# Hybrid layer: gated linear attention, sliding-window attention, state-space scan and MLP

A Trainium2 kernel in Tile, and a series of changes to it. Each change is traced through the code, then its result is given.

The kernel normalises 1024 rows and 16 meta rows, transposes them on TensorE and stores them as a high and a low part in the eight `hh` and eight `hl` tiles, 1040 columns each. Projections (`tm`, `fm`) multiply those tiles with split weights in the three `acc` banks, while `gla`, `swa` and `ssd` run one after another with bank pools of their own. The generators `zgen` and `ggen` are stepped by `zfill` and `fill` to place the gate projections among the branches, and their results go to the DRAM tiles `zd` and `gated`. After the branches, `branch` merges their outputs, and the output projection, the MLP and the final norm follow. The waits for data come from the tracked reads and writes of tiles, and a slot is reused only after the last reader of its earlier tile.

## The inputs

The reference program's inputs, by name, type and shape:

~~~text
x: float32 [1, 1024, 1024]
meta_tokens: float32 [16, 1024]
norm_mix: float32 [1, 1024]
w_in: float32 [1, 1024, 12592]
b_gate: float32 [1, 3072]
gla_w_gate_up: float32 [1, 16, 512]
gla_b_gate_up: float32 [1, 512]
gla_norm: float32 [1, 256]
swa_sinks: float32 [1, 16]
ssd_conv_w: float32 [1, 4, 3072]
ssd_conv_b: float32 [1, 3072]
ssd_dt_bias: float32 [1, 32]
ssd_A_log: float32 [1, 32]
ssd_D: float32 [1, 32]
ssd_norm: float32 [1, 2048]
w_branch_gla: float32 [1, 1024, 1024]
w_branch_swa: float32 [1, 1024, 1024]
w_branch_ssd: float32 [1, 2048, 1024]
w_out: float32 [1, 1024, 1024]
norm_mlp: float32 [1, 1024]
w_mlp_in: float32 [1, 1024, 4096]
w_mlp_out: float32 [1, 4096, 1024]
final_norm: float32 [1024]
~~~

## The kernel

This version passes the check below. Parts that the changes do not touch are left out, as marked.

~~~python
from contextlib import ExitStack
import concourse.bass as bass
import concourse.tile as tile
from concourse import mybir
from concourse.masks import make_identity
from concourse._compat import with_exitstack
F32 = mybir.dt.float32
F32R = mybir.dt.float32r
U32 = mybir.dt.uint32
AF = mybir.ActivationFunctionType
ALU = mybir.AluOpType
PSUM = bass.MemoryType.PSUM
DRAM = bass.MemoryType.DRAM
P = 128
D = 1024
KD = D // P
SEQ = 1024
NM = 16
T = NM + SEQ
NT = SEQ // P
EPS = 1e-6
GQ, GK, GV, GR, GLR = 0, 512, 1024, 2048, 3072
SQ, SK, SV = 3088, 4112, 4240
MZ, MX, MDT, GATE = 4368, 6416, 9488, 9520
MB, MC = MX + 2048, MX + 2560
PIECES = ((0, 346), (346, 346), (692, 348))
CONV_PIECES = ((0, 346), (342, 350), (688, 352))
HALVES = ((NM, 512), (NM + 512, 512))
NEG = -1e38
ZA = 2
FG, FS, FE = (1, 1, 1, 0), (1, 0, 1, 1), (1, 1, 1, 1)
HP = 600
def up(ap, axis, shape):
    return ap.unsqueeze(axis).broadcast_to(shape)
@with_exitstack
def hybrid_layer_kernel(ctx, tc, x, meta_tokens, norm_mix, w_in, b_gate, gla_w_gate_up, gla_b_gate_up,
                        gla_norm, swa_sinks, ssd_conv_w, ssd_conv_b, ssd_dt_bias, ssd_A_log, ssd_D, ssd_norm,
                        w_branch_gla, w_branch_swa, w_branch_ssd, w_out, norm_mlp, w_mlp_in, w_mlp_out,
                        final_norm, out):
    nc = tc.nc
    sub, add, mult, amax, amin = ALU.subtract, ALU.add, ALU.mult, ALU.max, ALU.min
    x2d = x[0]
    w_in2 = w_in[0]
    w_in_v = w_in2.rearrange("(k p) c -> p k c", p=P)
    out2d = out[0]
    const = ctx.enter_context(tc.tile_pool(name="const", bufs=1))
    wp = ctx.enter_context(tc.tile_pool(name="wp", bufs=2))
    dram = ctx.enter_context(tc.tile_pool(name="dram", bufs=1, space=DRAM))
    p1 = ctx.enter_context(ExitStack())
    acc = p1.enter_context(tc.tile_pool(name="acc", bufs=3, space=PSUM))
    sm = ctx.enter_context(tc.tile_pool(name="sm", bufs=4))
    def acc_tile():
        return acc.tile([P, 512], F32, tag="acc", name="acc_ps")
    def bank(pool, tag, bufs):
        return pool.tile([P, 512], F32, tag=tag, name=f"ps_{tag}", bufs=bufs)
    def bank_pool(name):
        return tc.tile_pool(name=name, bufs=1, space=PSUM, reuse_waits="tile")
    ident = const.tile([P, P], F32, name="ident")
    make_identity(nc, ident)
    mhalf = const.tile([P, 8], F32, name="mhalf")
    nc.gpsimd.memset(mhalf, -0.5)
    causal = const.tile([P, P], F32, name="causal")
    nc.gpsimd.memset(causal, 1.0)
    nc.gpsimd.affine_select(out=causal, in_=causal, pattern=[[1, P]], compare_op=ALU.is_ge, fill=0.0,
                            base=0, channel_multiplier=-1)
    causal_u = causal.bitcast(U32)
    def rstd_of(ss, n, name, rows=P, cols=1):
        ms = sm.tile([P, 8], F32, tag="ms", name="ms")
        nc.vector.tensor_scalar(ms[:rows, :cols], ss, 1.0 / n, EPS, op0=mult, op1=add)
        rs = sm.tile([P, 8], F32, tag="rs", name=name)
        nc.gpsimd.tensor_tensor(rs[:rows, :cols], ms[:rows, :cols], mhalf[:rows, :cols], ALU.pow)
        return rs[:rows, :cols]
    vec_src = ((norm_mix, 8), (norm_mlp, 8), (gla_norm, 2), (ssd_norm, 16), (b_gate, 24),
               (gla_b_gate_up, 4), (ssd_conv_b, 24))
    NV = sum(n for _, n in vec_src)
    vecs = const.tile([P, NV], F32, name="vecs")
    cw = const.tile([P, 4, 24], F32, name="cw")
    with tc.tile_pool(name="ld", bufs=1) as ld, bank_pool("bld") as bk:
        rows = ld.tile([P, P], F32, name="vrows")
        r0 = 0
        for src, n in vec_src:
            nc.scalar.dma_start(rows[r0:r0 + n, :], src[0].rearrange("(k p) -> k p", p=P))
            r0 += n
        ps = bank(bk, "a", 2)
        nc.tensor.transpose(out=ps[:, :NV], in_=rows[:NV, :], identity=ident[:NV, :NV])
        nc.vector.tensor_copy(vecs, ps[:, :NV])
        rows2 = ld.tile([P, P], F32, name="vrows2")
        nc.scalar.dma_start(rows2[:96, :], ssd_conv_w[0].rearrange("j (k p) -> (j k) p", p=P))
        ps = bank(bk, "a", 2)
        nc.tensor.transpose(out=ps[:, :96], in_=rows2[:96, :], identity=ident[:96, :96])
        nc.vector.tensor_copy(cw.rearrange("p j k -> p (j k)"), ps[:, :96])
    offs = {}
    r0 = 0
    for nm, (_, n) in zip(("nmix", "nmlp", "ngla", "nssd", "bgate", "bgk", "cb"), vec_src):
        offs[nm] = r0
        r0 += n
    def vec(nm, i):
        return vecs[:, offs[nm] + i:offs[nm] + i + 1]
    ogla = [dram.tile([2, P, SEQ], F32R, name=f"ogla{i}") for i in range(8)]
    oswa = dram.tile([2, D, SEQ], F32R, name="oswa")
    ossd = [dram.tile([2, 512, SEQ], F32R, name=f"ossd{g}") for g in range(4)]
    gated = [dram.tile([P, SEQ], F32, name=f"gate{i}") for i in range(24)]
    zd = [dram.tile([SEQ, 512], F32, name=f"zd{i}") for i in range(4)]
    acs_d = dram.tile([32, SEQ], F32, name="acs_d")
    dec_d = dram.tile([32, NT], F32, name="dec_d")
    def w_split(loads, cols, scales=None):
        raw = wp.tile([P, 2048], F32, tag="raw", name="w_raw")
        loads(raw)
        hi = wp.tile([P, 2048], F32R, tag="whi", name="w_hi")
        lo = wp.tile([P, 2048], F32R, tag="wlo", name="w_lo")
        if scales is not None:
            n = cols // len(scales)
            for i, sc in enumerate(scales):
                c = slice(i * n, (i + 1) * n)
                nc.scalar.activation(hi[:, c], raw[:, c], AF.Copy, scale=sc)
                nc.vector.scalar_tensor_tensor(out=lo[:, c], in0=raw[:, c], scalar=sc, in1=hi[:, c].bitcast(F32),
                                               op0=mult, op1=sub)
            return hi, lo
        h = cols // 2
        for c in (slice(0, h), slice(h, cols)):
            nc.scalar.copy(hi[:, c], raw[:, c])
            nc.vector.tensor_tensor(lo[:, c], raw[:, c], hi[:, c].bitcast(F32), sub)
        return hi, lo
    def w_cols(view, ranges, scales=None):
        tot = sum(n for _, n in ranges)
        def loads(raw):
            rv = raw[:, :KD * tot].rearrange("p (k c) -> p k c", k=KD)
            o = 0
            for c, n in ranges:
                nc.sync.dma_start(rv[:, :, o:o + n], view[:, :, c:c + n])
                o += n
        hi, lo = w_split(loads, KD * tot, scales)
        return (hi[:, :KD * tot].rearrange("p (k c) -> p k c", k=KD),
                lo[:, :KD * tot].rearrange("p (k c) -> p k c", k=KD))
    def mm3(ps, pairs):
        n = len(pairs)
        for i, (lh, ll, rh, rl) in enumerate(pairs):
            nc.tensor.matmul(ps, lhsT=lh, rhs=rh, start=(i == 0), stop=False)
            nc.tensor.matmul(ps, lhsT=lh, rhs=rl, start=False, stop=False)
            nc.tensor.matmul(ps, lhsT=ll, rhs=rh, start=False, stop=(i == n - 1))
    def evac_split(hi, lo, ps, scale):
        nc.scalar.activation(hi, ps, AF.Copy, scale=scale)
        nc.vector.scalar_tensor_tensor(out=lo, in0=ps, scalar=scale, in1=hi.bitcast(F32), op0=mult, op1=sub)
    with p1:
        hp = p1.enter_context(tc.tile_pool(name="hp", bufs=1, side="right"))
        fp = p1.enter_context(tc.tile_pool(name="fp", bufs=2, side="right"))
        hh = [hp.tile([P, T], F32R, name=f"hh{k}") for k in range(KD)]
        hl = [hp.tile([P, T], F32R, name=f"hl{k}") for k in range(KD)]
        def fm(w, off, width, pieces, evac):
            whi, wlo = w
            for c0, n in pieces:
                ps = acc_tile()
                mm3(ps[:width, :n], [(whi[:, k, off:off + width], wlo[:, k, off:off + width],
                                      hh[k][:, c0:c0 + n], hl[k][:, c0:c0 + n]) for k in range(KD)])
                evac(ps[:width, :n], c0, n)
        def tm(w, off, width, c0, n):
            whi, wlo = w
            ps = acc_tile()
            o = ps[:n, :width]
            for k in range(KD):
                h_h, h_l = hh[k][:, c0:c0 + n], hl[k][:, c0:c0 + n]
                nc.tensor.matmul(o, lhsT=h_h, rhs=whi[:, k, off:off + width], start=(k == 0), stop=False)
                nc.tensor.matmul(o, lhsT=h_h, rhs=wlo[:, k, off:off + width], start=False, stop=False)
                nc.tensor.matmul(o, lhsT=h_l, rhs=whi[:, k, off:off + width], start=False, stop=(k == KD - 1))
            return o
        def zgen(g):
            for i in range(2):
                w = w_cols(w_in_v, ((MZ + g * 512 + i * 256, 256),))
                for t in range(NT):
                    st = fp.tile([P, 256], F32, tag="zs", name="zst")
                    nc.scalar.activation(st, tm(w, 0, 256, NM + t * P, P), AF.Silu)
                    nc.sync.dma_start(zd[g][t * P:(t + 1) * P, i * 256:(i + 1) * 256], st)
                    yield
        def ggen():
            for i in range(12):
                w = w_cols(w_in_v, ((GATE + i * 256, 256),))
                for j in range(2):
                    for piece in HALVES:
                        def ev(ps, c0, n, ct=2 * i + j):
                            st = fp.tile([P, 512], F32, tag="gs", name="gst")
                            nc.scalar.activation(st, ps, AF.Identity, bias=vec("bgate", ct))
                            nc.sync.dma_start(gated[ct][:, c0 - NM:c0 - NM + n], st)
                        fm(w, j * P, P, (piece,), ev)
                yield
        zfillers = [zgen(g) for g in range(4)]
        gfiller = ggen()
        def run(it, n):
            for _ in range(n):
                if next(it, 0) == 0:
                    return
        def zfill(n, g=0):
            run(zfillers[g], n)
        def fill(n):
            run(gfiller, n)
        with tc.tile_pool(name="n1", bufs=4) as n1, bank_pool("bn1") as bk:
            def norm_rows(src, rows, nm):
                xt = n1.tile([P, D], F32, tag="xt", name="xt")
                nc.sync.dma_start(xt[:rows], src)
                h = n1.tile([P, D], F32, tag="h", name="h", bufs=6)
                ss = sm.tile([P, 1], F32, tag="ss", name="ss")
                nc.scalar.activation(h[:rows], xt[:rows], AF.Square, accum_out=ss[:rows])
                rs = rstd_of(ss[:rows], D, "rs1", rows)
                nc.vector.tensor_scalar(h[:rows], xt[:rows], rs, None, op0=mult)
                return h
            def half(b):
                hs = [norm_rows(x2d[t * P:(t + 1) * P, :], P, t) for t in range(4 * b, 4 * b + 4)]
                c0, n = HALVES[b]
                for k in range(KD):
                    ps = bank(bk, "a", 5)
                    for t in range(4):
                        nc.tensor.transpose(out=ps[:, t * P:(t + 1) * P], in_=hs[t][:, k * P:(k + 1) * P],
                                            identity=ident)
                    evac_split(hh[k][:, c0:c0 + n], hl[k][:, c0:c0 + n], ps, vec("nmix", k))
            hm = norm_rows(meta_tokens, NM, "m")
            half(0)
            zfill(4)
            for k in range(KD):
                ps = bank(bk, "a", 5)
                nc.tensor.transpose(out=ps[:, :NM], in_=hm[:NM, k * P:(k + 1) * P], identity=ident[:NM, :NM])
                evac_split(hh[k][:, :NM], hl[k][:, :NM], ps[:, :NM], vec("nmix", k))
            half(1)
            zfill(ZA)
        def gla():
            gc = es.enter_context(tc.tile_pool(name="gc", bufs=1, reuse_waits="tile"))
            gp = es.enter_context(tc.tile_pool(name="gp", bufs=1, reuse_waits="tile"))
            bk = es.enter_context(bank_pool("bgla"))
            wup = gc.tile([16, 512], F32, name="wup")
            nc.scalar.dma_start(wup, gla_w_gate_up[0])
            reset = gc.tile([P, T], F32, name="reset")
# ... lines 230 to 233 left out
            for i in range(3):
                a = gc.tile([P, P], F32, name=f"at{i}")
                nc.gpsimd.memset(a, 0.0)
                ats.append(a)
            for h in range(4):
                z = gp.tile([P, T], F32, tag="z", name="z")
                az = gp.tile([P, T], F32, tag="az", name="az")
                for c0, n in PIECES:
                    ps = bank(bk, "S", 1)
                    nc.tensor.matmul(ps[:, :n], lhsT=wup[:, h * P:(h + 1) * P], rhs=lrT[0:16, c0:c0 + n],
                                     start=True, stop=True)
                    nc.scalar.activation(az[:, c0:c0 + n], ps[:, :n], AF.Abs, bias=vec("bgk", h))
                    nc.vector.tensor_scalar(z[:, c0:c0 + n], ps[:, :n], vec("bgk", h), 0.0, op0=add, op1=amin)
                nc.scalar.activation(az, az, AF.Exp, scale=-1.0)
                nc.scalar.activation(az, az, AF.Ln, bias=1.0)
                nc.vector.tensor_tensor(z, z, az, sub)
                G = gp.tile([P, T], F32, tag="G", name="G")
# ... lines 251 to 253 left out
                s8 = [P, 8, 64]
                gle = up(Gr[:, :, 0, 63], 2, s8)
                glo = up(Gr[:, :, 1, 63], 2, s8)
                s16 = 1.0 / 16.0
                eg = gp.tile([P, SEQ], F32, tag="az", name="eg")
                nc.scalar.activation(eg, G[:, NM:], AF.Exp, scale=s16)
                kst = gp.tile([P, 8, 2, 64], F32, tag="kst", name="kst")
                kx = gp.tile([P, 8, 2, 64], F32, tag="kx", name="kx")
                ka = gp.tile([P, 8, 64], F32, tag="ka", name="ka")
                km = gp.tile([P, NM], F32, tag="km", name="km")
# ... lines 264 to 273 left out
                dab = gp.tile([P, 8], F32, tag="dab", name="dab")
# ... lines 275 to 277 left out
                vm = gp.tile([NM, 256], F32, tag="vm", name="vm")
                nc.scalar.copy(vm, tm(wv, 0, 256, 0, NM))
                for t in range(NT):
                    vtt = gp.tile([P, 256], F32, tag="vt", name="vt", bufs=8)
# ... lines 282 to 285 left out
                for t in range(NT):
                    rtt = gp.tile([P, 256], F32, tag="rt", name="rt", bufs=8)
# ... lines 288 to 290 left out
                kT = gp.tile([P, T], F32, tag="z", name="kT")
                def ek(ps, c0, n):
                    nc.scalar.copy(kT[:, c0:c0 + n], ps)
# ... lines 294 to 299 left out
                qd = gp.tile([P, SEQ], F32, tag="qd", name="qd")
                def eq(ps, c0, n):
                    nc.vector.scalar_tensor_tensor(out=qd[:, c0 - NM:c0 - NM + n], in0=ps, scalar=float(P) ** -0.5,
                                                   in1=eg[:, c0 - NM:c0 - NM + n], op0=mult, op1=mult)
                fm(wqk, P, P, HALVES, eq)
                qdr = qd.rearrange("p (a b t) -> p a b t", b=2, t=64)
                qx = gp.tile([P, 8, 2, 64], F32, tag="qx", name="qx")
                nc.gpsimd.tensor_copy(qx[:, :, 0, :], qdr[:, :, 0, :])
                nc.vector.tensor_tensor(qx[:, :, 1, :], qdr[:, :, 1, :], up(egr[:, :, 0, 63], 2, s8), mult)
                ktm = gp.tile([P, 8, P], F32, tag="ktm", name="ktm")
                for b in range(2):
                    ps = bank(bk, "tr", 1)
                    for i in range(4):
                        nc.tensor.transpose(out=ps[:, i * P:(i + 1) * P],
                                            in_=kst[:, 4 * b + i].rearrange("p b t -> p (b t)"), identity=ident)
                    nc.scalar.copy(ktm[:, 4 * b:4 * b + 4, :].rearrange("p a t -> p (a t)"), ps)
                kmt = gp.tile([NM, P], F32, tag="kmt", name="kmt")
# ... lines 317 to 324 left out
                S = gp.tile([P, 256], F32, tag="S", name="S", bufs=2)
                nc.vector.tensor_copy(S, ps[:, :256])
                ogs = []
                for p in range(8):
# ... lines 329 to 341 left out
                    if p < 7:
                        psS = bank(bk, "S", 1)
                        nc.tensor.matmul(psS[:, :256], lhsT=ktm[:, p, :], rhs=vt[p], start=True, stop=True)
                        S2 = gp.tile([P, 256], F32, tag="S", name="S", bufs=2)
                        nc.vector.scalar_tensor_tensor(out=S2, in0=S, scalar=dab[:, p:p + 1], in1=psS[:, :256],
                                                       op0=mult, op1=add)
                        S = S2
                    og = gp.tile([P, 256], F32, tag="og", name="og", bufs=5)
                    ss = sm.tile([P, 1], F32, tag="ss", name="gss")
# ... lines 351 to 354 left out
                    if p % 4 == 3:
                        for c in range(2):
# ... lines 357 to 360 left out
                            st = gp.tile([P, 2, 512], F32R, tag="st", name="gst", bufs=2)
# ... lines 362 to 365 left out
        def swa():
            sc = es.enter_context(tc.tile_pool(name="sc", bufs=1, reuse_waits="tile"))
            sp = es.enter_context(tc.tile_pool(name="sp", bufs=2, reuse_waits="tile"))
            bk = es.enter_context(bank_pool("bswa"))
            sinks = sc.tile([P, 16], F32, name="sinks")
            nc.scalar.dma_start(sinks, swa_sinks[0].partition_broadcast(P))
            m1 = sc.tile([P, 256], F32, name="m1")
            m0 = sc.tile([P, 144], F32, name="m0")
            nc.gpsimd.memset(m1, 0.0)
            nc.gpsimd.memset(m0, 0.0)
            def sel(ap, n, base, cm, step):
                nc.gpsimd.affine_select(out=ap, in_=ap, pattern=[[step, n]], compare_op=ALU.is_ge, fill=NEG,
                                        base=base, channel_multiplier=cm)
# ... lines 379 to 383 left out
            kT = sp.tile([P, T], F32, tag="pe", name="skT")
            vT = sp.tile([P, T], F32, tag="pe", name="svT")
# ... lines 386 to 388 left out
            for s in range(2):
                src, oth = slice(64 * s, 64 * s + 64), slice(64 - 64 * s, 128 - 64 * s)
                kh = sc.tile([P, T], F32R, name=f"kh{s}")
                kl = sc.tile([P, T], F32R, name=f"kl{s}")
# ... lines 393 to 397 left out
            vv = [sc.tile([P, NT, P], F32R, name=f"vv{s}") for s in range(2)]
            vvm = [sc.tile([NM, P], F32R, name=f"vvm{s}") for s in range(2)]
            def vsplit(dst, ps, s):
                nc.scalar.copy(dst[..., 0:64], ps[..., 64 * s:64 * s + 64])
                nc.vector.tensor_tensor(dst[..., 64:128], ps[..., 64 * s:64 * s + 64], dst[..., 0:64].bitcast(F32), sub)
# ... lines 403 to 414 left out
            for s in range(2):
                kh, kl = kk[s]
                for jg in range(2):
                    h0 = 8 * s + 4 * jg
                    w = w_cols(w_in_v, ((SQ + h0 * 64, 256),))
                    qq = [sp.tile([P, SEQ], F32R, tag="qq", name="qq", bufs=6) for _ in range(4)]
                    for j in range(2):
                        def ev(ps, c0, n, j=j):
                            c = slice(c0 - NM, c0 - NM + n)
                            q0, q1 = qq[2 * j][:, c], qq[2 * j + 1][:, c]
                            nc.scalar.activation(q0[0:64], ps[0:64], AF.Copy, scale=0.125)
                            nc.scalar.activation(q1[64:128], ps[64:128], AF.Copy, scale=0.125)
                            nc.vector.scalar_tensor_tensor(out=q0[64:128], in0=ps[0:64], scalar=0.125,
                                                           in1=q0[0:64].bitcast(F32), op0=mult, op1=sub)
                            nc.vector.scalar_tensor_tensor(out=q1[0:64], in0=ps[64:128], scalar=0.125,
                                                           in1=q1[64:128].bitcast(F32), op0=mult, op1=sub)
# ... lines 431 to 435 left out
        def swa_block(sp, bk, sinks, m0, m1, kh, kl, vv, vvm, qq, h0, b):
# ... lines 437 to 441 left out
            pe = sp.tile([P, 4, 256], F32, tag="pe", name="pe")
            mxs = sp.tile([P, 4], F32, tag="mxs", name="mxs")
            zs = sp.tile([P, 4], F32, tag="zs", name="zs")
# ... lines 445 to 455 left out
            es_ = sp.tile([P, 4], F32, tag="es", name="es")
# ... lines 457 to 464 left out
            nc.gpsimd.tensor_tensor(pe[:, :, :nk], pe[:, :, :nk], up(zs, 2, [P, 4, nk]), mult)
            pso = bank(bk, "o", 1)
            for ip, (k0, n, v) in enumerate(parts):
                pst = bank(bk, "tr", 2)
                for j in range(4):
                    nc.tensor.transpose(out=pst[:n, j * P:(j + 1) * P], in_=pe[:, j, k0:k0 + n], identity=ident)
                pT = sp.tile([P, 2, 512], F32R, tag="pT", name="pT", bufs=3)
                nc.scalar.copy(pT[:n, 0, :], pst[:n])
# ... lines 473 to 476 left out
            t = sp.tile([64, 512], F32, tag="ot", name="ot")
            nc.scalar.copy(t, pso[64:128])
            nc.vector.tensor_tensor(t, pso[0:64], t, add)
            st = sp.tile([64, 2, 512], F32R, tag="st", name="sst", bufs=1)
# ... lines 481 to 486 left out
        def ssd(g):
            CH = 512
            zfill(1000, g)
            BF = ep.tile([P, T], F32, tag="BF", name="BF")
            CF = ep.tile([P, T], F32, tag="CF", name="CF")
            BT = ep.tile([P, NT + 1, P], F32, tag="BT", name="BT")
            xT = ep.tile([P, NT + 1, CH], F32, tag="xT", name="xT")
            def conv(w, off, ct, dst):
                def ev(ps, c0, n):
                    lead = 4 if c0 else 0
                    d0, m = c0 + lead, n - lead
                    nc.scalar.activation(dst[:, d0:d0 + m], ps[:, lead:], AF.Identity, scale=cw[:, 3, ct:ct + 1],
                                         bias=vec("cb", ct))
                    for j in range(2, -1, -1):
                        sh = 3 - j
                        o = 0 if lead else sh
                        d = dst[:, d0 + o:d0 + m]
                        nc.vector.scalar_tensor_tensor(out=d, in0=ps[:, lead + o - sh:n - sh], scalar=cw[:, j, ct:ct + 1],
                                                       in1=d, op0=mult, op1=add)
                    nc.scalar.activation(dst[:, d0:d0 + m], dst[:, d0:d0 + m], AF.Silu)
                fm(w, off, P, CONV_PIECES, ev)
            def to_tm(src, dst, c0):
                ps = bank(bk, "tr", 2)
                nc.tensor.transpose(out=ps[:NM, :P], in_=src[:, 0:NM], identity=ident)
                nc.vector.tensor_copy(dst[:NM, NT, c0:c0 + P], ps[:NM, :P])
                for b in range(2):
                    ps = bank(bk, "tr", 2)
                    for i in range(4):
                        t = 4 * b + i
                        nc.tensor.transpose(out=ps[:, i * P:(i + 1) * P], in_=src[:, NM + t * P:NM + (t + 1) * P],
                                            identity=ident)
                    nc.scalar.copy(dst[:, 4 * b:4 * b + 4, c0:c0 + P], ps.rearrange("p (a t) -> p a t", a=4))
            for i in range(2):
                w = w_cols(w_in_v, ((MX + g * CH + i * 256, 256),))
                for j in range(2):
                    xF = ep.tile([P, T], F32, tag="xF", name="xF", bufs=2)
# ... lines 523 to 529 left out
            def r3(ap):
                return ap.rearrange("p (h c) -> p h c", h=8)
            def tcol(t, a, rows=P):
                return up(tms[:rows, t, a * 32 + 8 * g:a * 32 + 8 * g + 8], 2, [rows, 8, 64])
            cb = ep.tile([P, NT, P], F32, tag="cb", name="cb")
            for b in range(2):
                ps = bank(bk, "tr", 2)
                for i in range(4):
                    cs = slice(NM + (4 * b + i) * P, NM + (4 * b + i + 1) * P)
                    nc.tensor.matmul(ps[:, i * P:(i + 1) * P], lhsT=BF[:, cs], rhs=CF[:, cs], start=True, stop=True)
                nc.vector.tensor_tensor(cb[:, 4 * b:4 * b + 4, :], ps.rearrange("p (a t) -> p a t", a=4),
                                        up(causal, 1, [P, 4, P]), mult)
            xe = ep.tile([P, CH], F32, tag="xe", name="xe", bufs=2)
            nc.vector.tensor_tensor(r3(xe[:NM]), r3(xT[:NM, NT, :]), tcol(NT, 3, NM), mult)
            ps = bank(bk, "y", 3)
            nc.tensor.matmul(ps, lhsT=BT[:NM, NT, :], rhs=xe[:NM], start=True, stop=True)
            S = ep.tile([P, CH], F32, tag="S", name="S", bufs=2)
            nc.vector.tensor_copy(S, ps)
            fill(FE[g])
            with tc.high_priority(offset=HP):
                for c in range(NT):
                    cs = slice(NM + c * P, NM + (c + 1) * P)
                    ab = ep.tile([P, 8, P], F32, tag="ab", name="ab", bufs=2)
                    nc.sync.dma_start(ab, acs_d[8 * g:8 * g + 8, c * P:(c + 1) * P].partition_broadcast(P))
                    zt = ep.tile([P, CH], F32, tag="zt", name="zt", bufs=2)
                    nc.sync.dma_start(zt, zd[g][c * P:(c + 1) * P, :])
                    nc.gpsimd.tensor_tensor(ab, ab, up(tms[:, c, 32 + 8 * g:40 + 8 * g], 2, [P, 8, P]), sub)
                    nc.vector.tensor_scalar(ab, ab, 0.0, None, op0=amin)
                    nc.scalar.activation(ab, ab, AF.Exp)
                    nc.vector.tensor_tensor(ab, ab, up(cb[:, c, :], 1, [P, 8, P]), mult)
                    xd = ep.tile([P, CH], F32, tag="xd", name="xd", bufs=2)
                    nc.vector.tensor_tensor(r3(xd), r3(xT[:, c, :]), tcol(c, 0), mult)
                    psD = bank(bk, "y", 3)
                    for h in range(8):
                        nc.tensor.matmul(psD[:, h * 64:(h + 1) * 64], lhsT=ab[:, h, :], rhs=xd[:, h * 64:(h + 1) * 64],
                                         start=True, stop=True)
                    psY = bank(bk, "y", 3)
                    nc.tensor.matmul(psY, lhsT=CF[:, cs], rhs=S, start=True, stop=True)
                    y = ep.tile([P, CH], F32, tag="y", name="y", bufs=2)
                    nc.gpsimd.tensor_tensor(r3(y), r3(xT[:, c, :]), up(db[:, 8 * g:8 * g + 8], 2, s3), mult)
                    t2 = ep.tile([P, CH], F32, tag="t2", name="t2", bufs=1)
                    nc.vector.tensor_tensor(r3(t2), r3(psY), tcol(c, 2), mult)
                    nc.vector.tensor_tensor(y, y, psD, add)
                    nc.vector.tensor_tensor(y, y, t2, add)
                    if c < NT - 1:
                        xe = ep.tile([P, CH], F32, tag="xe", name="xe", bufs=2)
                        nc.gpsimd.tensor_tensor(r3(xe), r3(xT[:, c, :]), tcol(c, 3), mult)
                        psS = bank(bk, "y", 3)
                        nc.tensor.matmul(psS, lhsT=BT[:, c, :], rhs=xe, start=True, stop=True)
                        S2 = ep.tile([P, CH], F32, tag="S", name="S", bufs=2)
                        nc.gpsimd.tensor_tensor(r3(S2), r3(S), up(decb[:, 8 * g:8 * g + 8, c], 2, s3), mult)
                        nc.vector.tensor_tensor(S2, S2, psS, add)
                        S = S2
                    nc.vector.tensor_tensor(y, y, zt, mult)
                    ss = sm.tile([P, 1], F32, tag="ss", name="yss")
                    nc.scalar.activation(zt, y, AF.Square, accum_out=ss)
                    rs = rstd_of(ss, CH, "yrs")
                    nc.scalar.activation(y, y, AF.Copy, scale=rs)
                    ps = bank(bk, "tr", 2)
                    for i in range(4):
                        nc.tensor.transpose(out=ps[:, i * P:(i + 1) * P], in_=y[:, i * P:(i + 1) * P], identity=ident)
                    st = ep.tile([P, 2, CH], F32R, tag="st", name="yst", bufs=2)
                    nc.scalar.copy(st[:, 0, :], ps)
# ... lines 593 to 597 left out
        lrT = es.enter_context(tc.tile_pool(name="gl", bufs=1)).tile([16, T], F32, name="lrT")
        tms = hp.tile([P, NT + 1, P], F32, name="tms")
        with tc.tile_pool(name="dtp", bufs=1, reuse_waits="tile") as dp, bank_pool("bdt") as bk:
            def loads(raw):
                rv = raw[:, :KD * 64].rearrange("p (k c) -> p k c", k=KD)
                nc.gpsimd.memset(rv[:, :, 16:32], 0.0)
                nc.sync.dma_start(rv[:, :, 0:16], w_in_v[:, :, GLR:GLR + 16])
                nc.sync.dma_start(rv[:, :, 32:64], w_in_v[:, :, MDT:MDT + 32])
            hi, lo = w_split(loads, KD * 64)
            w = (hi[:, :KD * 64].rearrange("p (k c) -> p k c", k=KD), lo[:, :KD * 64].rearrange("p (k c) -> p k c", k=KD))
            dtb = dp.tile([64, 1], F32, name="dtb")
            nc.scalar.dma_start(dtb[32:64, :], ssd_dt_bias[0].unsqueeze(1))
            an = dp.tile([64, 1], F32, name="an")
            nc.scalar.dma_start(an[32:64, :], ssd_A_log[0].unsqueeze(1))
            r = slice(32, 64)
            nc.scalar.activation(an[r], an[r], AF.Exp)
            nc.vector.tensor_scalar(an[r], an[r], -1.0, None, op0=mult)
            e = dp.tile([64, T], F32, name="dte")
            dt = dp.tile([64, T], F32, name="dt")
            def ev(ps, c0, n):
                nc.scalar.copy(lrT[:, c0:c0 + n], ps[0:16])
                nc.scalar.activation(e[r, c0:c0 + n], ps[r], AF.Abs, bias=dtb[r])
                nc.vector.tensor_scalar(dt[r, c0:c0 + n], ps[r], dtb[r], 0.0, op0=add, op1=amax)
            fm(w, 0, 64, PIECES, ev)
            wv_ = dp.tile([64, T], F32, name="dtw")
            ln = dp.tile([64, T], F32, name="dtl")
            nc.scalar.activation(e[r], e[r], AF.Exp, scale=-1.0)
            nc.vector.tensor_scalar(wv_[r], e[r], 1.0, None, op0=add)
            nc.scalar.activation(ln[r], wv_[r], AF.Ln)
            nc.vector.tensor_tensor(dt[r], dt[r], ln[r], add)
            nc.vector.tensor_scalar(ln[r], wv_[r], -1.0, None, op0=add)
            nc.vector.tensor_tensor(e[r], e[r], ln[r], sub)
            nc.vector.reciprocal(wv_[r], wv_[r])
            nc.vector.tensor_tensor(e[r], e[r], wv_[r], mult)
            nc.vector.tensor_tensor(dt[r], dt[r], e[r], add)
            stk = dp.tile([P, T], F32, name="stk")
            nc.vector.tensor_scalar(ln[r], dt[r], an[r], None, op0=mult)
            rst = dp.tile([64, T], F32, name="rst")
            nc.gpsimd.memset(rst[r], 1.0)
# ... lines 637 to 642 left out
            nc.vector.tensor_tensor(wv_[r, NM:].rearrange("p (c t) -> p c t", t=P),
                                    sr[:, :, P - 1:P].broadcast_to([32, NT, P]), sr, sub)
            nc.vector.tensor_scalar(wv_[r, 0:NM], stk[r, 0:NM], stk[r, NM - 1:NM], -1.0, op0=sub, op1=mult)
            nc.scalar.activation(wv_[r], wv_[r], AF.Exp)
            nc.vector.tensor_tensor(stk[96:128], dt[r], wv_[r], mult)
            for t in range(NT + 1):
                ps = bank(bk, "tr", 4)
                c0, n = (NM + t * P, P) if t < NT else (0, NM)
                nc.tensor.transpose(out=ps[:n, :P], in_=stk[:, c0:c0 + n], identity=ident)
                nc.vector.tensor_copy(tms[:n, t, :], ps[:n, :P])
            nc.sync.dma_start(acs_d, stk[r, NM:])
            nc.sync.dma_start(dec_d.unsqueeze(2), stk[64:96, NM:].rearrange("p (c t) -> p c t", t=P)[:, :, P - 1:P])
        zfill(1000)
        decb = hp.tile([P, 32, NT], F32, name="decb")
        nc.sync.dma_start(decb, dec_d.partition_broadcast(P))
        db = hp.tile([P, 32], F32, name="db")
        nc.scalar.dma_start(db, ssd_D[0].partition_broadcast(P))
        with es:
            gla()
        with ExitStack() as es:
            swa()
        with tc.tile_pool(name="ep", bufs=1, reuse_waits="tile") as ep, bank_pool("bssd") as bk:
            for g in range(4):
                ssd(g)
        fill(1000)
    with ExitStack() as p2:
        op = p2.enter_context(tc.tile_pool(name="op", bufs=24, reuse_waits="tile"))
        mp = p2.enter_context(tc.tile_pool(name="mp", bufs=8, reuse_waits="tile"))
        tp = p2.enter_context(tc.tile_pool(name="tp", bufs=2, reuse_waits="tile"))
        pp = p2.enter_context(tc.tile_pool(name="pp", bufs=8, space=PSUM, reuse_waits="tile"))
        def ps_tile():
            return pp.tile([P, 512], F32, tag="pp", name="pp_ps")
        def hl_tile():
            return op.tile([P, 2, 512], F32R, tag="o", name="o")
        merged = [mp.tile([P, SEQ], F32, tag="m", name=f"mg{i}") for i in range(8)]
        def mm6(ps, w, j, xs, k, n):
            for t, st, sp_ in ((0, True, False), (1, False, True)):
                lh = w[t][:, k, j * P:(j + 1) * P]
                for b in range(2):
                    nc.tensor.matmul(ps[b], lhsT=lh, rhs=xs[b][:, 0, :], start=(st and k == 0),
                                     stop=(sp_ and k == n - 1))
                    if t == 0:
                        nc.tensor.matmul(ps[b], lhsT=lh, rhs=xs[b][:, 1, :], start=False, stop=False)
        def branch(src, br, wv, first, scales=None):
            o = []
            for k in range(KD):
                row = []
                for b in range(2):
                    t = hl_tile()
                    nc.gpsimd.dma_start(t, src[k].rearrange("s p t -> p s t")[:, :, b * 512:(b + 1) * 512])
                    row.append(t)
                o.append(row)
            for i in range(4):
# ... lines 696 to 700 left out
                for j in range(2):
                    ct = 2 * i + j
                    for b in range(2):
                        g = tp.tile([P, 512], F32, tag="g", name="g", bufs=4)
# ... lines 705 to 712 left out
        def kview(w):
            return w.rearrange("(k p) c -> p k c", p=P)
        branch(ogla, 0, kview(w_branch_gla[0]), True)
        branch([oswa[:, k * P:(k + 1) * P, :] for k in range(KD)], 1, kview(w_branch_swa[0]), False)
        for q in range(2):
# ... lines 718 to 728 left out
        for t in range(NT):
            xt = mp.tile([P, D], F32, tag="m", name=f"x2_{t}")
            nc.sync.dma_start(xt, x2d[t * P:(t + 1) * P, :])
            x2.append(xt)
        fnb = tp.tile([P, D], F32, name="fnb", bufs=1)
        nc.sync.dma_start(fnb, final_norm.partition_broadcast(P))
        def tm2(ps, lhs, rhs):
            n = len(lhs)
            for i in range(n):
                x, (rh, rl) = lhs[i], rhs[i]
                nc.tensor.matmul(ps, lhsT=x[:, 0], rhs=rh, start=(i == 0), stop=False)
                nc.tensor.matmul(ps, lhsT=x[:, 0], rhs=rl, start=False, stop=False)
                nc.tensor.matmul(ps, lhsT=x[:, 1], rhs=rh, start=False, stop=(i == n - 1))
        wout_v = kview(w_out[0])
        for i in range(4):
            w = w_cols(wout_v, ((i * 256, 256),))
            for t in range(NT):
                ps = ps_tile()
                b, ts = t // 4, slice((t % 4) * P, (t % 4 + 1) * P)
# ... lines 748 to 751 left out
        def row_rstd(t, sq):
            ss = sm.tile([P, 1], F32, tag="ss", name="ss2")
            nc.scalar.activation(sq, x2[t], AF.Square, accum_out=ss)
            return rstd_of(ss, D, "rs2")
        h2 = []
        for b in range(2):
            hs = []
            for t in range(4 * b, 4 * b + 4):
                h = tp.tile([P, D], F32, tag="h2", name="h2", bufs=4)
                rs = row_rstd(t, h)
                nc.vector.tensor_scalar(h, x2[t], rs, None, op0=mult)
                hs.append(h)
            for k in range(KD):
                ps = ps_tile()
                for t in range(4):
                    nc.tensor.transpose(out=ps[:, t * P:(t + 1) * P], in_=hs[t][:, k * P:(k + 1) * P], identity=ident)
                t = hl_tile()
                evac_split(t[:, 0, :], t[:, 1, :], ps, vec("nmlp", k))
                h2.append(t)
        wmi_v = kview(w_mlp_in[0])
        NB = 16
        for blk in range(NB):
            w = w_cols(wmi_v, ((blk * 256, 256),))
            hid = []
            for j in range(2):
                for b in range(2):
# ... lines 778 to 780 left out
                    rl = tp.tile([P, 512], F32, tag="g", name="rl", bufs=4)
# ... lines 782 to 787 left out
            def loads(raw, blk=blk):
                nc.sync.dma_start(raw.rearrange("p (k c) -> p k c", k=2), kview(w_mlp_out[0][blk * 256:(blk + 1) * 256, :]))
            wo = w_split(loads, 2048)
            for t in range(NT):
# ... lines 792 to 799 left out
                if blk == NB - 1:
                    y = tp.tile([P, D], F32, tag="h2", name="yout", bufs=4)
# ... lines 802 to 804 left out
_INS = ['x', 'meta_tokens', 'norm_mix', 'w_in', 'b_gate', 'gla_w_gate_up', 'gla_b_gate_up', 'gla_norm',
        'swa_sinks', 'ssd_conv_w', 'ssd_conv_b', 'ssd_dt_bias', 'ssd_A_log', 'ssd_D', 'ssd_norm',
        'w_branch_gla', 'w_branch_swa', 'w_branch_ssd', 'w_out', 'norm_mlp', 'w_mlp_in', 'w_mlp_out',
        'final_norm']
_OUTS = [((1, 1024, 1024), 'float32')]
def kernel(**inputs):
    import numpy as _np
    import concourse.bacc as _bacc
    import concourse.tile as _tile
    from concourse import mybir as _mybir
    from concourse.bass_utils import run_bass_kernel_spmd as _run
    nc = _bacc.Bacc("TRN2", target_bir_lowering=False, num_devices=1)
    arrays, args = {}, []
    for name in _INS:
        a = _np.ascontiguousarray(inputs[name])
        arrays[f"in_{name}_dram"] = a
        args.append(nc.dram_tensor(f"in_{name}_dram", a.shape, _mybir.dt.from_np(a.dtype), kind="ExternalInput").ap())
    for i, (shape, dtype) in enumerate(_OUTS):
        dt = _mybir.dt.from_np(_np.dtype(dtype))
        args.append(nc.dram_tensor(f"out_{i}_dram", shape, dt, kind="ExternalOutput").ap())
    with _tile.TileContext(nc) as tc:
        hybrid_layer_kernel(tc, *args)
    r = _run(nc, [arrays], core_ids=[0])
    got = tuple(r.results[0][f"out_{i}_dram"] for i in range(len(_OUTS)))
    return got[0]
~~~

## The check

Each version is built for the chip and then run in the instruction-level simulator with its race detector on. The run must end, and the outputs must be finite and agree with the reference within bounds. A version can fail by a data race (a PSUM bank conflict among them), a semaphore race, a deadlock, NaN or inf, wrong values, a read of memory that it has not written, or a refusal by the build. The simulator fills memory that was never written with NaN and refuses most reads of bytes that still belong to an earlier tile. Tile gives a tile its slot at its first write; tiles of one tag take their slots in the order in which the code first writes them, while other ready work may be reordered; a deadlock over slots is found when the kernel is built.

## Change 1, to the kernel above

~~~diff
--- before.py
+++ after.py
@@ -28,7 +28,7 @@
 HALVES = ((NM, 512), (NM + 512, 512))
 NEG = -1e38
 ZA = 2
-FG, FS, FE = (1, 1, 1, 0), (1, 0, 1, 1), (1, 1, 1, 1)
+FG, FS, FE, FA = (1, 1, 1, 0), (1, 0, 1, 1), (1, 1, 1, 1), (0, 1)
 HP = 600
 def up(ap, axis, shape):
     return ap.unsqueeze(axis).broadcast_to(shape)
@@ -192,10 +192,12 @@
             run(zfillers[g], n)
         def fill(n):
             run(gfiller, n)
-        with tc.tile_pool(name="n1", bufs=4) as n1, bank_pool("bn1") as bk:
-            def norm_rows(src, rows, nm):
+        with tc.tile_pool(name="n1", bufs=9, reuse_waits="tile") as n1, bank_pool("bn1") as bk:
+            def load_rows(src, rows):
                 xt = n1.tile([P, D], F32, tag="xt", name="xt")
                 nc.sync.dma_start(xt[:rows], src)
+                return xt
+            def norm_rows(xt, rows):
                 h = n1.tile([P, D], F32, tag="h", name="h", bufs=6)
                 ss = sm.tile([P, 1], F32, tag="ss", name="ss")
                 nc.scalar.activation(h[:rows], xt[:rows], AF.Square, accum_out=ss[:rows])
@@ -203,7 +205,7 @@
                 nc.vector.tensor_scalar(h[:rows], xt[:rows], rs, None, op0=mult)
                 return h
             def half(b):
-                hs = [norm_rows(x2d[t * P:(t + 1) * P, :], P, t) for t in range(4 * b, 4 * b + 4)]
+                hs = [norm_rows(xts[t], P) for t in range(4 * b, 4 * b + 4)]
                 c0, n = HALVES[b]
                 for k in range(KD):
                     ps = bank(bk, "a", 5)
@@ -211,14 +213,29 @@
                         nc.tensor.transpose(out=ps[:, t * P:(t + 1) * P], in_=hs[t][:, k * P:(k + 1) * P],
                                             identity=ident)
                     evac_split(hh[k][:, c0:c0 + n], hl[k][:, c0:c0 + n], ps, vec("nmix", k))
-            hm = norm_rows(meta_tokens, NM, "m")
+            xts = [load_rows(x2d[t * P:(t + 1) * P, :], P) for t in range(4)]
+            rows = n1.tile([P, P], F32, name="vrows", bufs=1)
+            r0 = 0
+            for src, n in vec_src:
+                nc.scalar.dma_start(rows[r0:r0 + n, :], src[0].rearrange("(k p) -> k p", p=P))
+                r0 += n
+            ps = bank(bk, "a", 5)
+            nc.tensor.transpose(out=ps[:, :NV], in_=rows[:NV, :], identity=ident[:NV, :NV])
+            nc.vector.tensor_copy(vecs, ps[:, :NV])
+            rows2 = n1.tile([P, P], F32, name="vrows2", bufs=1)
+            nc.scalar.dma_start(rows2[:96, :], ssd_conv_w[0].rearrange("j (k p) -> (j k) p", p=P))
+            ps = bank(bk, "a", 5)
+            nc.tensor.transpose(out=ps[:, :96], in_=rows2[:96, :], identity=ident[:96, :96])
+            nc.vector.tensor_copy(cw.rearrange("p j k -> p (j k)"), ps[:, :96])
             half(0)
             zfill(4)
+            xts += [load_rows(x2d[t * P:(t + 1) * P, :], P) for t in range(4, NT)]
+            half(1)
+            hm = norm_rows(load_rows(meta_tokens, NM), NM)
             for k in range(KD):
                 ps = bank(bk, "a", 5)
                 nc.tensor.transpose(out=ps[:, :NM], in_=hm[:NM, k * P:(k + 1) * P], identity=ident[:NM, :NM])
                 evac_split(hh[k][:, :NM], hl[k][:, :NM], ps[:, :NM], vec("nmix", k))
-            half(1)
             zfill(ZA)
         def gla():
             gc = es.enter_context(tc.tile_pool(name="gc", bufs=1, reuse_waits="tile"))
@@ -554,9 +571,9 @@
                     zt = ep.tile([P, CH], F32, tag="zt", name="zt", bufs=2)
                     nc.sync.dma_start(zt, zd[g][c * P:(c + 1) * P, :])
                     nc.gpsimd.tensor_tensor(ab, ab, up(tms[:, c, 32 + 8 * g:40 + 8 * g], 2, [P, 8, P]), sub)
-                    nc.vector.tensor_scalar(ab, ab, 0.0, None, op0=amin)
                     nc.scalar.activation(ab, ab, AF.Exp)
-                    nc.vector.tensor_tensor(ab, ab, up(cb[:, c, :], 1, [P, 8, P]), mult)
+                    nc.vector.scalar_tensor_tensor(out=ab, in0=ab, scalar=1.0, in1=up(cb[:, c, :], 1, [P, 8, P]),
+                                                   op0=amin, op1=mult)
                     xd = ep.tile([P, CH], F32, tag="xd", name="xd", bufs=2)
                     nc.vector.tensor_tensor(r3(xd), r3(xT[:, c, :]), tcol(c, 0), mult)
                     psD = bank(bk, "y", 3)
@@ -822,7 +839,7 @@
     for i, (shape, dtype) in enumerate(_OUTS):
         dt = _mybir.dt.from_np(_np.dtype(dtype))
         args.append(nc.dram_tensor(f"out_{i}_dram", shape, dt, kind="ExternalOutput").ap())
-    with _tile.TileContext(nc) as tc:
+    with _tile.TileContext(nc, schedule_with_timeline_sim=True) as tc:
         hybrid_layer_kernel(tc, *args)
     r = _run(nc, [arrays], core_ids=[0])
     got = tuple(r.results[0][f"out_{i}_dram"] for i in range(len(_OUTS)))
~~~

The change moves the row loads ahead of `norm_rows`, repeats the `vecs` and `cw` loads inside `n1`, puts the meta rows after `half(1)`, clamps `ab` after `Exp`, and turns on `schedule_with_timeline_sim`. Two things are to be checked: whether every `ab` entry is finite when the `psD` matmuls read it, and whether `n1` and `bn1` have a slot for each tile still to be read.

`nc.vector.scalar_tensor_tensor` takes the smaller of `ab` and 1.0 and multiplies it by `cb`, which `causal` has set to 0 wherever t < p. In that arithmetic even +inf becomes 1.0 and then 0, so what `psD` reads is finite.

In `n1` nine `xt` tiles (4 + 4 + 1) meet `bufs=9`. The nine `h` tiles share six slots, and each reuse waits only for transposes written earlier. Five `bn1` banks and three `acc` banks make eight, which is all of PSUM. The slots hold.

What remains is the value `Exp` itself writes. `acs_d` carries the running sum of `dt[r]` times the negative `an[r]`, so the GpSimd subtract leaves a positive number in `ab` for t < p, built from up to 127 steps. `nc.scalar.activation(ab, ab, AF.Exp)` now follows directly. fp32 ends near an exponent of 88.7; steps of 0.69 at a rate of 2 pass it after 65. `Exp` writes +inf into `ab` before the clamp runs. The product would survive this, but the check rejects inf.

Verdict: it produces NaN or inf.

Result: the version produced NaN or inf.

~~~text
NonfiniteError: dt.float32@ab_8663_set:[[1024, 128], [1, 1024]]_acted has 15578 nonfinite elements, 11.88507080078125%
~~~

## Change 2, to the kernel above

~~~diff
--- before.py
+++ after.py
@@ -28,7 +28,7 @@
 HALVES = ((NM, 512), (NM + 512, 512))
 NEG = -1e38
 ZA = 2
-FG, FS, FE = (1, 1, 1, 0), (1, 0, 1, 1), (1, 1, 1, 1)
+FG, FS, FE, FA = (1, 1, 1, 0), (1, 0, 1, 1), (1, 1, 1, 1), (0, 1)
 HP = 600
 def up(ap, axis, shape):
     return ap.unsqueeze(axis).broadcast_to(shape)
@@ -192,10 +192,12 @@
             run(zfillers[g], n)
         def fill(n):
             run(gfiller, n)
-        with tc.tile_pool(name="n1", bufs=4) as n1, bank_pool("bn1") as bk:
-            def norm_rows(src, rows, nm):
+        with tc.tile_pool(name="n1", bufs=9, reuse_waits="tile") as n1, bank_pool("bn1") as bk:
+            def load_rows(src, rows):
                 xt = n1.tile([P, D], F32, tag="xt", name="xt")
                 nc.sync.dma_start(xt[:rows], src)
+                return xt
+            def norm_rows(xt, rows):
                 h = n1.tile([P, D], F32, tag="h", name="h", bufs=6)
                 ss = sm.tile([P, 1], F32, tag="ss", name="ss")
                 nc.scalar.activation(h[:rows], xt[:rows], AF.Square, accum_out=ss[:rows])
@@ -203,7 +205,7 @@
                 nc.vector.tensor_scalar(h[:rows], xt[:rows], rs, None, op0=mult)
                 return h
             def half(b):
-                hs = [norm_rows(x2d[t * P:(t + 1) * P, :], P, t) for t in range(4 * b, 4 * b + 4)]
+                hs = [norm_rows(xts[t], P) for t in range(4 * b, 4 * b + 4)]
                 c0, n = HALVES[b]
                 for k in range(KD):
                     ps = bank(bk, "a", 5)
@@ -211,14 +213,29 @@
                         nc.tensor.transpose(out=ps[:, t * P:(t + 1) * P], in_=hs[t][:, k * P:(k + 1) * P],
                                             identity=ident)
                     evac_split(hh[k][:, c0:c0 + n], hl[k][:, c0:c0 + n], ps, vec("nmix", k))
-            hm = norm_rows(meta_tokens, NM, "m")
+            xts = [load_rows(x2d[t * P:(t + 1) * P, :], P) for t in range(4)]
+            rows = n1.tile([P, P], F32, name="vrows", bufs=1)
+            r0 = 0
+            for src, n in vec_src:
+                nc.scalar.dma_start(rows[r0:r0 + n, :], src[0].rearrange("(k p) -> k p", p=P))
+                r0 += n
+            ps = bank(bk, "a", 5)
+            nc.tensor.transpose(out=ps[:, :NV], in_=rows[:NV, :], identity=ident[:NV, :NV])
+            nc.vector.tensor_copy(vecs, ps[:, :NV])
+            rows2 = n1.tile([P, P], F32, name="vrows2", bufs=1)
+            nc.scalar.dma_start(rows2[:96, :], ssd_conv_w[0].rearrange("j (k p) -> (j k) p", p=P))
+            ps = bank(bk, "a", 5)
+            nc.tensor.transpose(out=ps[:, :96], in_=rows2[:96, :], identity=ident[:96, :96])
+            nc.vector.tensor_copy(cw.rearrange("p j k -> p (j k)"), ps[:, :96])
             half(0)
             zfill(4)
+            xts += [load_rows(x2d[t * P:(t + 1) * P, :], P) for t in range(4, NT)]
+            half(1)
+            hm = norm_rows(load_rows(meta_tokens, NM), NM)
             for k in range(KD):
                 ps = bank(bk, "a", 5)
                 nc.tensor.transpose(out=ps[:, :NM], in_=hm[:NM, k * P:(k + 1) * P], identity=ident[:NM, :NM])
                 evac_split(hh[k][:, :NM], hl[k][:, :NM], ps[:, :NM], vec("nmix", k))
-            half(1)
             zfill(ZA)
         def gla():
             gc = es.enter_context(tc.tile_pool(name="gc", bufs=1, reuse_waits="tile"))
@@ -659,8 +676,10 @@
         nc.scalar.dma_start(db, ssd_D[0].partition_broadcast(P))
         with es:
             gla()
+        fill(FA[0])
         with ExitStack() as es:
             swa()
+        fill(FA[1])
         with tc.tile_pool(name="ep", bufs=1, reuse_waits="tile") as ep, bank_pool("bssd") as bk:
             for g in range(4):
                 ssd(g)
@@ -822,7 +841,7 @@
     for i, (shape, dtype) in enumerate(_OUTS):
         dt = _mybir.dt.from_np(_np.dtype(dtype))
         args.append(nc.dram_tensor(f"out_{i}_dram", shape, dt, kind="ExternalOutput").ap())
-    with _tile.TileContext(nc) as tc:
+    with _tile.TileContext(nc, schedule_with_timeline_sim=True) as tc:
         hybrid_layer_kernel(tc, *args)
     r = _run(nc, [arrays], core_ids=[0])
     got = tuple(r.results[0][f"out_{i}_dram"] for i in range(len(_OUTS)))
~~~

The change splits `load_rows` from `norm_rows`, repeats the `vecs` and `cw` loads inside `n1`, puts the meta rows after `half(1)`, adds `fill(FA[0])` and `fill(FA[1])`, and turns on `schedule_with_timeline_sim`. Two things are to be checked: whether `n1` and `bn1` have a slot for each tile still to be read, and whether every `gated` tile is written completely before `branch` reads it.

The `xt` tiles are four, then four, then one for the meta rows: nine tiles for `bufs=9`, so none is reused. The `h` tiles are also nine, in six slots; the seventh waits for the first, whose last reader is a k = 7 transpose of `half(0)`, earlier in the code. `bn1` hands 2 + 8 + 8 + 8 tiles through five banks, each freed by copies that need nothing later, and with the three of `acc` this fills the eight banks. `n1` needs 36 + 24 + 1 KiB per partition, beside about 65 for `hh` and `hl`, 48 for `wp` and 6 for `fp`. Each wait points backwards, so the other scheduling mode finds no circle.

`ggen` makes 12 trips, each writing two tiles in two halves: 48 writes of 512 columns, which cover 24 `gated` tiles of 1024. `fill(FA[0])` is `fill(0)` and steps nothing; `fill(FA[1])` takes one trip while `acc` and `fp` are open. `fill(1000)` then runs the generator to its end, before `branch` is called.

Verdict: it passes the check.

Result: the version passed the check.

## Change 3, on top of change 2

~~~diff
--- before.py
+++ after.py
@@ -75,20 +75,6 @@
     NV = sum(n for _, n in vec_src)
     vecs = const.tile([P, NV], F32, name="vecs")
     cw = const.tile([P, 4, 24], F32, name="cw")
-    with tc.tile_pool(name="ld", bufs=1) as ld, bank_pool("bld") as bk:
-        rows = ld.tile([P, P], F32, name="vrows")
-        r0 = 0
-        for src, n in vec_src:
-            nc.scalar.dma_start(rows[r0:r0 + n, :], src[0].rearrange("(k p) -> k p", p=P))
-            r0 += n
-        ps = bank(bk, "a", 2)
-        nc.tensor.transpose(out=ps[:, :NV], in_=rows[:NV, :], identity=ident[:NV, :NV])
-        nc.vector.tensor_copy(vecs, ps[:, :NV])
-        rows2 = ld.tile([P, P], F32, name="vrows2")
-        nc.scalar.dma_start(rows2[:96, :], ssd_conv_w[0].rearrange("j (k p) -> (j k) p", p=P))
-        ps = bank(bk, "a", 2)
-        nc.tensor.transpose(out=ps[:, :96], in_=rows2[:96, :], identity=ident[:96, :96])
-        nc.vector.tensor_copy(cw.rearrange("p j k -> p (j k)"), ps[:, :96])
     offs = {}
     r0 = 0
     for nm, (_, n) in zip(("nmix", "nmlp", "ngla", "nssd", "bgate", "bgk", "cb"), vec_src):
@@ -236,6 +222,7 @@
                 ps = bank(bk, "a", 5)
                 nc.tensor.transpose(out=ps[:, :NM], in_=hm[:NM, k * P:(k + 1) * P], identity=ident[:NM, :NM])
                 evac_split(hh[k][:, :NM], hl[k][:, :NM], ps[:, :NM], vec("nmix", k))
+            half(1)
             zfill(ZA)
         def gla():
             gc = es.enter_context(tc.tile_pool(name="gc", bufs=1, reuse_waits="tile"))
~~~

The change removes the `ld` block that loads `vecs` and `cw` early, leaving the load inside `n1`, and adds a call of `half(1)` after the meta rows. Two things are to be checked: whether `vecs` and `cw` are written before every instruction that reads them, and whether the `xts` tiles still hold their rows when the added `half(1)` reads them and rewrites `hh` and `hl`.

Inside `n1`, the seven loads fill 86 rows of `rows` and `nc.vector.tensor_copy(vecs, ps[:, :NV])` copies all 86 columns; `rows2` gives the 96 columns of `cw`. Both stand before `half(0)`. The first read of `vecs` is `vec("nmix", k)` in the `evac_split` of `half(0)`, and `ggen` and `conv`, which take `vec("bgate", ct)` and `cw`, are stepped later. The tracked write-to-read order therefore covers every reader.

`xts[4]` to `xts[7]` are the fifth to eighth `xt` tiles, the meta rows are the ninth, and `bufs=9` gives each its own slot. `norm_rows` reads `xt` and does not write it, so the rows are intact for the second call. Its four `h` tiles are numbers 10 to 13 in six slots and wait for numbers 4 to 7, whose transposes all stand earlier. The call rewrites columns 528 to 1039 of `hh` and `hl` with equal values. `zfill(4)` had read only columns 16 to 527, and `zfill(ZA)` follows the rewrite, so no reader sees a half-made tile.

Verdict: it passes the check.

Result: the version passed the check.

## Change 4, on top of change 3

~~~diff
--- before.py
+++ after.py
@@ -222,7 +222,6 @@
                 ps = bank(bk, "a", 5)
                 nc.tensor.transpose(out=ps[:, :NM], in_=hm[:NM, k * P:(k + 1) * P], identity=ident[:NM, :NM])
                 evac_split(hh[k][:, :NM], hl[k][:, :NM], ps[:, :NM], vec("nmix", k))
-            half(1)
             zfill(ZA)
         def gla():
             gc = es.enter_context(tc.tile_pool(name="gc", bufs=1, reuse_waits="tile"))
~~~

The change removes the call of `half(1)` that stands between the meta-row loop and `zfill(ZA)`. Two things are to be checked: whether columns `NM + 512` onward of every `hh` and `hl` tile are written before `zfill(ZA)` and later projections read them, and whether the `h` and `bn1` slots are freed in an order that lets the meta rows follow the remaining `half(1)`.

`HALVES[1]` is (528, 512). In the version it starts from, one `half(1)` stands right after `xts += [load_rows(...)` and a second after the meta rows; the diff takes away the second only. The first writes columns 528 to 1039 of all eight `hh` and `hl` tiles, `half(0)` has written 16 to 527, and the meta loop writes 0 to 15. `zfill(ZA)` takes t = 4 and 5, columns 528 to 783, and comes after all three. The `PIECES` of later projections end at 1040, so every column they read is written.

The `h` tiles are now four, four and one. `hm` is the ninth in six slots and waits for the third of `half(0)`, released by the last of its eight transposes. Those transposes need a `bn1` bank, and the five banks are freed by the copies into `vecs` and `cw` and by `evac_split`, whose scale comes from `vecs`, copied before `half(0)`. The first five of the meta loop's eight banks wait for banks of `half(1)`, and the last three for its own first three. No wait points to later code, so the meta rows follow without a circle.

Verdict: it passes the check.

Result: the version passed the check.

## Change 5, to the kernel above

~~~diff
--- before.py
+++ after.py
@@ -218,7 +218,6 @@
                 ps = bank(bk, "a", 5)
                 nc.tensor.transpose(out=ps[:, :NM], in_=hm[:NM, k * P:(k + 1) * P], identity=ident[:NM, :NM])
                 evac_split(hh[k][:, :NM], hl[k][:, :NM], ps[:, :NM], vec("nmix", k))
-            half(1)
             zfill(ZA)
         def gla():
             gc = es.enter_context(tc.tile_pool(name="gc", bufs=1, reuse_waits="tile"))
~~~

The change removes the call of `half(1)` that stands between the meta-row loop and `zfill(ZA)`. Two things are to be checked: whether columns `NM + 512` onward of every `hh` and `hl` tile are written before any matmul in `tm` or `fm` reads them, and whether the row tiles `zfill(ZA)` takes from `zgen` lie within the written columns.

`half(0)` writes columns 16 to 527 of each `hh` and `hl` tile, because `HALVES[0]` is (16, 512). The meta loop writes columns 0 to 15 through `hh[k][:, :NM]`. `HALVES[1]`, columns 528 to 1039, was written by `half(1)` alone, and its only call is the line taken away. Columns 528 onward of all 16 tiles are therefore never written, and rows 512 to 1023 of `x2d` are not even loaded for the norm.

`zfill(4)` steps `zgen(0)` through t = 0 to 3, which reads columns 16 to 527 and is sound. `zfill(ZA)` with `ZA = 2` resumes the same generator at t = 4, so `tm(w, 0, 256, NM + t * P, P)` starts at column 16 + 512 = 528. Its first matmul, at k = 0, takes `hh[0][:, 528:656]` as `lhsT`, and none of those 128 columns has been written. In code order this is the first such read. On a chip the matmul would take whatever SBUF held, so the gate values would be wrong there too.

Verdict: it reads memory that it has not written, or goes out of bounds.

Result: the version read memory that it had not written, or went out of bounds.

~~~text
RuntimeError: Attempt to read data for sbuf tensor hh0_154 (id: 13) accessed memory that's uninitialized
~~~

## Change 6, on top of change 2

~~~diff
--- before.py
+++ after.py
@@ -676,10 +676,8 @@
         nc.scalar.dma_start(db, ssd_D[0].partition_broadcast(P))
         with es:
             gla()
-        fill(FA[0])
         with ExitStack() as es:
             swa()
-        fill(FA[1])
         with tc.tile_pool(name="ep", bufs=1, reuse_waits="tile") as ep, bank_pool("bssd") as bk:
             for g in range(4):
                 ssd(g)
@@ -841,7 +839,7 @@
     for i, (shape, dtype) in enumerate(_OUTS):
         dt = _mybir.dt.from_np(_np.dtype(dtype))
         args.append(nc.dram_tensor(f"out_{i}_dram", shape, dt, kind="ExternalOutput").ap())
-    with _tile.TileContext(nc, schedule_with_timeline_sim=True) as tc:
+    with _tile.TileContext(nc) as tc:
         hybrid_layer_kernel(tc, *args)
     r = _run(nc, [arrays], core_ids=[0])
     got = tuple(r.results[0][f"out_{i}_dram"] for i in range(len(_OUTS)))
~~~

The change removes the calls `fill(FA[0])` and `fill(FA[1])` around `swa()` and builds `TileContext` without `schedule_with_timeline_sim`. Two things are to be checked: whether the remaining `fill` calls run `ggen` to its end so that every `gated` tile is written before `branch` reads it, and whether the default scheduling finds a slot for every `n1` and `bn1` tile without deadlock.

`run` calls `next(it, 0)` and stops when the generator is exhausted. `ggen` has 12 trips, each writing both halves of two `gated` tiles, 24 tiles in all. `fill(FA[0])` was `fill(0)` and stepped nothing, and `fill(FA[1])` was one trip. Without it that trip is taken by a later call, since the generator resumes where it stopped. `fill(FE[g])` in `ssd` steps it once per g, and `fill(1000)`, after the `ep` pool closes and while `acc` is still open, takes every remaining trip. `branch` is called after that, so all 48 writes precede its reads.

The slots rest on counts, not on the scheduling mode. Nine `xt` tiles have nine slots. Nine `h` tiles share six; numbers 7 to 9 wait for numbers 1 to 3, read last by the k = 7 transposes of `half(0)`. The 26 `bn1` tiles pass through five banks, each freed by a copy whose inputs are written earlier, and `acc` holds the other three. Tiles of one tag are first written in code order, so no wait closes a circle.

Verdict: it passes the check.

Result: the version passed the check.
